# A change to a kernel

A Trainium2 kernel in Tile. Each change is traced through the code before it is run; then its result is given, and at the end why.

## The inputs

From the reference program:

~~~python
D_MODEL = 1024
BATCH = 1
SEQ = 1024
DEPTH = 1
GRID_W = 64
D_MIX = D_MODEL
EPS = 1e-6
CONV_W = 256
CONV_K = 3
NA_HEADS = 4
NA_DH = 64
NA_W = NA_HEADS * NA_DH
NA_KH = 8
NA_KW = 16
GDN_HEADS = 4
GDN_DK = 128
GDN_DV = 128
GDN_W = GDN_HEADS * GDN_DV
GDN_CONV_K = 3
GDN_CHUNK = 64
GDN_QKV = 2 * GDN_HEADS * GDN_DK + GDN_W
IN_SPLITS = (CONV_W, CONV_W, CONV_W, NA_W, NA_W, NA_W, GDN_QKV, GDN_W, 2 * GDN_HEADS, 2 * GDN_HEADS)
D_IN = 3 * CONV_W + 3 * NA_W + GDN_QKV + GDN_W + 4 * GDN_HEADS
N_GROUPS = 4
EXPERTS_PER_GROUP = 8
N_EXPERTS = N_GROUPS * EXPERTS_PER_GROUP
TOP_K = 2
D_EXPERT = 512
MOE_BLOCK = 256
kernel_name = "hybrid_parallel_conv_na_gdn_hmoe_encoder"
~~~

The reference program's inputs, by name, type and shape:

~~~text
x: float32 [1, 1024, 1024]
c: float32 [1, 1024]
norm_mix_w: float32 [1, 1024]
norm_ffn_w: float32 [1, 1024]
w_ada: float32 [1, 1024, 6144]
b_ada: float32 [1, 6144]
w_in: float32 [1, 1024, 3600]
conv_a_w: float32 [1, 3, 256]
na_rpb: float32 [1, 4, 15, 31]
gdn_conv_w: float32 [1, 3, 1536]
gdn_a_log: float32 [1, 2, 4]
gdn_dt_bias: float32 [1, 2, 4]
gdn_norm_w: float32 [1, 128]
w_out: float32 [1, 1024, 1024]
router_group_w: float32 [1, 1024, 4]
router_group_b: float32 [1, 4]
router_expert_w: float32 [1, 1024, 32]
router_expert_b: float32 [1, 32]
expert_w1: float32 [1, 32, 1024, 512]
expert_w3: float32 [1, 32, 1024, 512]
expert_w2: float32 [1, 32, 512, 1024]
final_norm_w: float32 [1024]
~~~

## The kernel

This version passes the check below. Parts that the changes do not touch are left out, as marked.

~~~python
from contextlib import ExitStack
import numpy as np
import concourse.bass as bass
import concourse.tile as tile
from concourse import mybir
F32 = mybir.dt.float32
F32R = mybir.dt.float32r
I32 = mybir.dt.int32
AF = mybir.ActivationFunctionType
OP = mybir.AluOpType
AX = mybir.AxisListType
PSUM = bass.MemoryType.PSUM
P = 128
T = 1024
# ... lines 15 to 30 left out
def _body(ctx, tc, nc, I, O):
    pe, act, dve, pool, sp = nc.tensor, nc.scalar, nc.vector, nc.gpsimd, nc.sync
# ... lines 33 to 43 left out
    M = {n: ident if not i else masks[:, i - 1] if i < 4 else emasks[:, i - 4] for i, n in enumerate(MASKS)}
# ... lines 45 to 47 left out
    def split(hi, lo, src):
        return act.copy(hi, src), dve.tensor_sub(lo, src, hi.bitcast(F32))
    half = const.tile([P, 8], F32, name="half")
    dve.memset(half, -0.5)
    dram = ctx.enter_context(tc.tile_pool(name="dram", bufs=1, space=bass.MemoryType.DRAM))
    def rsqrt_col(dst, src, scale, eps):
        n = src.shape[-1]
        t = small.tile([P, n], F32, name=f"rs{n}", tag=f"rs{n}")
        dve.tensor_scalar(t, src, scale, eps, op0=OP.mult, op1=OP.add)
# ... lines 57 to 75 left out
    qkv_d = dram.tile([12, P, T], F32, name="qkv_d")
# ... lines 77 to 98 left out
    def rounds(*threads, until=None):
        live = list(threads)
        left = list(threads if until is None else until)
        while left:
            for g in list(live):
                if next(g, live) is live:
# ... lines 105 to 111 left out
    def fast(g, n):
        for i, _ in enumerate(g):
# ... lines 114 to 128 left out
    def wload(kind, i, q=sp):
        src = win[kind][i]
        _, nk, n = src.shape
        w = wview(F32, "wr", nk, n)
        q.dma_start(w.rearrange("p k n -> p (k n)"), src.rearrange("p k n -> p (k n)"))
# ... lines 134 to 170 left out
    def x_turn(t, xn, xnT):
        for h in range(2):
# ... lines 173 to 175 left out
            act.copy(xnT[:, 4 * h:4 * h + 4, t % 4 * P:(t % 4 + 1) * P], pt)
# ... lines 177 to 193 left out
    for i in range(2):
        acc = st.tile([P, D], F32, name=f"acc{i}")
        for k in range(KT):
# ... lines 197 to 201 left out
            if i == 0 and k == 2:
                sp.dma_start(iota, I["iota"].to_broadcast([P, P]))
# ... lines 204 to 248 left out
    def tick():
        for g in list(behind):
            if next(g, behind) is behind:
# ... lines 252 to 301 left out
    def tok_first(ws, evac):
        n_ = ws[0][0].shape[-1]
        for ts in ((0, 1, 2), (3,), (4, 5, 6), (7,)):
            pss = [psm.tile([P, 512], F32, name="mm") for t in ts]
            for k in range(KT):
                wh, wl = ws[k // 4]
                for t, ps in zip(ts, pss):
                    for i, (a, b) in enumerate(((hl, wh), (hh, wl), (hh, wh))):
# ... lines 310 to 313 left out
    def zero_fill():
# ... lines 315 to 317 left out
        for c in range(NT):
            sp.dma_start(t_d[c].rearrange("a (p i f) -> (a p) i f", i=8, f=129), zt[:, None, :].to_broadcast([P, 8, 129]))
            yield
    def late_rows():
# ... lines 322 to 332 left out
        for n, (i, h, k, dst, nm) in enumerate(todo):
            c = slice(h * 512, (h + 1) * 512)
# ... lines 335 to 362 left out
    def gates():
        yield from _gates(nc, tc, I, lt, psl, M, ga_sb, par, asc, ones, g_d, ga_d, gb_d, cols, totc)
        for a in range(2):
            p = slice(64 * a, 64 * a + 64)
# ... lines 367 to 369 left out
    def evac_v(t, ps):
        act.copy(v_sb[:, t], ps[:, :256])
        dve.tensor_copy(ga_sb[:, t], ps[:, 256:272])
    def evac_q(hp, h, ps):
        c = slice(h * 512, (h + 1) * 512)
        for j in range(2):
            src = ps[64 * j:64 * j + 64]
            q = qs[2 * hp + j]
            act.activation(q[0:64, c], src, AF.Copy, scale=0.125)
            dve.scalar_tensor_tensor(q[64:128, c], src, 0.125, q[0:64, c].bitcast(F32),
                                     op0=OP.mult, op1=OP.subtract)
    def evac_k(hp, h, ps):
        c = slice(h * 512, (h + 1) * 512)
        for j in range(2):
            src = ps[64 * j:64 * j + 64]
            ka, kb = k1[2 * hp + j], k2[2 * hp + j]
            act.copy(ka[0:64, c], src)
            act.copy(ka[64:128, c], src)
            dve.tensor_sub(kb[0:64, c], src, ka[0:64, c].bitcast(F32))
            dve.tensor_sub(kb[64:128, c], src, ka[0:64, c].bitcast(F32))
    held = {}
# ... lines 391 to 399 left out
    def evac_gq(i, h, ps):
        x = padded(i) if h == 0 else held["x"]
        act.copy(x[:, 1 + h * 512:1 + (h + 1) * 512], ps)
        if h == 1:
# ... lines 404 to 408 left out
            sp.dma_start(qkv_d[i], t1)
    def evac_cc(m, h, ps):
        if h == 0:
            held["cc"] = gx.tile([P, T], F32, name="t1")
        act.copy(held["cc"][:, h * 512:(h + 1) * 512], ps)
# ... lines 414 to 418 left out
    def evac_cb(m, h, ps):
        c = slice(h * 512, (h + 1) * 512)
# ... lines 421 to 453 left out
    def na_scores(hp, b, j, bias, nb, psn):
        inner = 2 <= b <= 5
        nk = 576 if inner else 512
        kn = nk // 2
# ... lines 458 to 460 left out
        for g in range(2):
            kc = slice(rs * 64 + g * kn, rs * 64 + (g + 1) * kn)
            pe.matmul(s[:, g, :kn], qs[h][:, b * P:(b + 1) * P], k1[h][:, kc], start=True, stop=False)
            pe.matmul(s[:, g, :kn], qs[h][:, b * P:(b + 1) * P], k2[h][:, kc], start=False, stop=True)
        pv = nb.tile([P, 576], F32, name="pr")[:, :nk]
        nm = small.tile([P, 1], F32, name="nm")
        dve.tensor_tensor_reduce(out=pv.rearrange("p (a b) -> p a b", a=2), in0=s[:, :, :kn],
# ... lines 468 to 476 left out
    def na_thread(hp, nb, psn):
# ... lines 478 to 481 left out
        for it in todo + [None]:
# ... lines 483 to 487 left out
                cur = it, na_scores(hp, b, j, bias[j], nb, psn)
            yield
            if prev:
                (hp, b, j), (pv, nk, rs) = prev
                nch = (nk + P - 1) // P
                if j == 0:
                    po = psn.tile([P, 2, P], F32, name="po")
                pT = nb.tile([P, 5, P], F32, name="pT")
                pt = psn.tile([P, 4, P], F32, name="pt")
                for c in range(4):
                    pe.transpose(pt[:, c], pv[:, c * P:(c + 1) * P], ident)
                act.copy(pT[:, 0:4], pt)
                if nch == 5:
                    pe.transpose(po[:64, 1], pv[:, 512:576], ident)
                    act.copy(pT[:64, 4], po[:64, 1])
                yield
                for c in range(nch):
                    w = min(P, nk - c * P)
                    pe.matmul(po[64 * j:64 * j + 64, 0], v_sb[:w, rs // 2 + c, (2 * hp + j) * 64:(2 * hp + j + 1) * 64],
                              pT[:w, c], start=c == 0, stop=c == nch - 1)
                if j == 1:
                    yo = nb.tile([P, P], F32, name="yo")
                    act.copy(yo, po[:, 0])
                    sp.dma_start(yc_d[2 + hp, :, b * P:(b + 1) * P], yo)
            prev = cur
            yield
        na_done.append(hp)
    na_ready = []
    def begin(hp):
        def f(ws):
            while len(na_done) < hp:
                yield
            operands()
        return [], f
    def ready(hp):
        def f(ws):
            na_ready.append(hp)
            yield
        return [], f
    def p1():
        gq = [proj_feat(1536 + P * i, evac_gq, i) for i in range(12)]
        return proj(*(g for hp in range(2) for g in (begin(hp), *qk[hp], ready(hp), *gq[6 * hp:6 * hp + 6])))
    nb = nctx.enter_context(tc.tile_pool(name="nb", bufs=2, side="right"))
    psn = nctx.enter_context(tc.tile_pool(name="psn", bufs=1, space=PSUM, side="right"))
    behind += [gates(), zero_fill(), late_rows()]
    rounds(chain(p1(), every=2), chain(na_thread(0, nb, psn), na_thread(1, nb, psn)))
    while behind:
        tick()
    lctx.close()
    nctx.close()
    actx = ctx.enter_context(ExitStack())
    qctx = ctx.enter_context(ExitStack())
    g1p = qctx.enter_context(tc.tile_pool(name="g1p", bufs=1, side="right"))
    gq = qctx.enter_context(tc.tile_pool(name="gq", bufs=2, side="right"))
    psg = qctx.enter_context(tc.tile_pool(name="psg", bufs=2, space=PSUM, side="right"))
    gc = actx.enter_context(tc.tile_pool(name="gc", bufs=2))
    psc = actx.enter_context(tc.tile_pool(name="psc", bufs=3, space=PSUM))
    H4 = [P, 4, P]
    colv = cols.rearrange("p q (d h c) -> p q d h c", d=2, h=4)
    c2v = cc2.rearrange("p (u c) a -> p u c a", c=NT)
    gav, gbv = (x.rearrange("(u s) j -> u (s j)", s=16) for x in (ga_d, gb_d))
    def m4(n):
        return M[n][:, None, :].to_broadcast(H4)
    def b4(ap):
        return ap[:, :, None].to_broadcast(H4)
    def tr4(src, ps):
        p_ = ps.tile(H4, F32, name="g")
        for h in range(4):
            pe.transpose(p_[:, h], src[:, h], ident)
        return p_
    def mm4(lhsT, rhs, ps):
        p_ = ps.tile(H4, F32, name="g")
        for h in range(4):
            pe.matmul(p_[:, h], lhsT[:, h], rhs[:, h], start=True, stop=True)
        return p_
    def dense(ap):
        return bass.AP(tensor=ap.tensor, offset=ap.offset, ap=[[P, P], [HS, 4], [1, P]])
    def blocks(ap):
        return bass.AP(tensor=ap.tensor, offset=ap.offset, ap=[[16 * P + 16, 32], [P, 16], [1, 16]])
    def flat(t):
# ... lines 568 to 581 stand in the diff
        act.activation(R, R, AF.Abs)
        act.activation(R, R, AF.Exp, scale=-1.0)
        m = gq.tile(H4, F32, name="m")
        act.copy(m, R[:, 4:8])
        dve.copy_predicated(m, ui4, R[:, 0:4])
        sq = gq.tile([P, P], F32, name="sq", bufs=1)
        pk = tr4(f[:, 4:8], psg)
        ssk = small.tile([P, 4], F32, name="ssk")
        for h in range(4):
            act.activation(sq, pk[:, h], AF.Square, accum_out=ssk[:, h:h + 1])
        rk = small.tile([P, 4], F32, name="rk")
        rsqrt_col(rk, ssk, 1.0, EPS)
        kn = gq.tile(H4, F32, name="kn")
        dve.tensor_mul(kn, pk, b4(rk))
        sp.dma_start(w_d[c, 3], flat(kn))
        yield
        pq = tr4(f[:, 0:4], psg)
        for h in range(4):
            act.activation(sq, pq[:, h], AF.Square, accum_out=ssq[:, c, h:h + 1])
        yield
        vt = gq.tile(H4, F32, name="vt", bufs=1)
        act.copy(vt, tr4(f[:, 8:12], psg))
        sp.dma_start(w_d[c, 4], flat(vt))
        yield
        kT = gq.tile(H4, F32, name="kT")
        act.copy(kT, tr4(kn, psg))
        sp.dma_start(kn_d[c], flat(kT))
        yield
        pkq = mm4(kT, f[:, 0:4], psg)
        dve.tensor_mul(m, pkq, m)
        sp.dma_start(w_d[c, 2], flat(m))
        yield True
        X, L = R[:, 4:8], R[:, 0:4]
        dve.copy_predicated(L, ui4, X)
        dve.tensor_mul(L, mm4(kT, kT, psg), L)
        for h in range(4):
            dve.tensor_scalar_mul(X[:, h], L[:, h], colv[:, 1, 1, h, c:c + 1])
            dve.tensor_scalar_mul(L[:, h], L[:, h], colv[:, 1, 0, h, c:c + 1])
        dve.copy_predicated(L, ui4, X)
        sp.dma_start(dense(l_d[c, 0]), L)
        yield
        LT = R[:, 4:8]
        act.copy(LT, tr4(L, psg))
# ... lines 625 to 639 stand in the diff
        N = g1p.tile([P, 2, 16, 16], F32, name="N")
        for i, c in enumerate(cs):
            for a in range(2):
                sp.dma_start(N[32 * i:32 * i + 32, a], blocks(l_d[c, a]))
        W = g1p.tile([P, 2, 16, 16], F32, name="W")
        pool.memset(W, 0.0)
        Wf = W.rearrange("p a i j -> p a (i j)")
        pool.memset(Wf[:, :, 0:256:17], 1.0)
        pr = g1p.tile([P, 2, 15, 15], F32, name="prod")
        for i in range(1, 16):
            dve.tensor_tensor(pr[:, :, :i, :i], N[:, :, i, None, :i].to_broadcast([P, 2, i, i]),
                              W[:, :, :i, :i].rearrange("p a j c -> p a c j"), op=OP.mult)
            dve.tensor_reduce(W[:, :, i, :i], pr[:, :, :i, :i], axis=AX.X, op=OP.add)
            if i % 2:
                yield
        pool.memset(Wf[:, 1, 0:256:17], 0.0)
        Z = g1p.tile([P, 2, 16, 16], F32, name="Z")
        pool.tensor_add(Z[:, 0], W[:, 0], W[:, 1].rearrange("p i j -> p j i"))
        pool.tensor_add(Z[:, 1], W[:, 1], W[:, 0].rearrange("p i j -> p j i"))
        for i, c in enumerate(cs):
            for a in range(2):
                sp.dma_start(blocks(t_d[c, a]), Z[32 * i:32 * i + 32, a])
        done_b.update(cs)
        yield
    def prep_c(c):
        while c not in done_b:
            yield
        LT = gc.tile(H4, F32, name="LT")
        sp.dma_start(LT, dense(l_d[c, 1]))
        TT = gc.tile([P, 2, 4, P], F32, name="TT")
        for a in range(2):
            sp.dma_start(TT[:, a], dense(t_d[c, a]))
        yield
        for s in (16, 32, 64):
            BT = gc.tile(H4, F32, name="BT")
            D1 = gc.tile(H4, F32, name="D1")
            D2 = gc.tile(H4, F32, name="D2")
            pool.tensor_mul(BT, LT, m4(f"b{s}"))
            dve.tensor_mul(D1, TT[:, 0], m4(f"m{s}"))
            pool.tensor_mul(D2, TT[:, 1], m4(f"m{s}"))
            yield
            Y = gc.tile(H4, F32, name="Y")
            act.copy(Y, mm4(BT, D1, psc))
            yield
            if s < 64:
                dve.tensor_add(TT[:, 0], mm4(D2, Y, psc), TT[:, 0])
            dve.tensor_add(TT[:, 1], mm4(Y, D2, psc), TT[:, 1])
            yield
        for d, n in ((0, "ui"), (1, "li"))[::1 if c < 4 else -1]:
            to = gc.tile(H4, F32, name="to")
            for h in range(4):
                dve.scalar_tensor_tensor(to[:, h], TT[:, 1, h], colv[:, 2, d, h, c:c + 1], M[n], op0=OP.mult, op1=OP.mult)
            sp.dma_start(w_d[c, d], flat(to))
# ... lines 693 to 706 stand in the diff
    C = P
    mo = ctx.enter_context(tc.tile_pool(name="mo", bufs=1, side="right"))
    run = mo.tile([P, E], F32, name="run")
    dve.memset(run, 0.0)
    tab = mo.tile([P, 2, E], F32, name="tab")
    dve.memset(tab, 0.0)
    pos = mo.tile([P, 2, NT], F32, name="pos")
    eid = mo.tile([P, NT, 2], F32, name="eid")
    slot = mo.tile([P, NT, 2, 2], F32, name="slot")
    ix = mo.tile([P, E], I32, name="ix")
    nov = mo.tile([P, E], F32, name="nov")
    oend = mo.tile([P, E], F32, name="oend")
    novi = mo.tile([1, 1], I32, name="novi")
    bt = mo.tile([P, 1], F32, name="bt")
    oacc = mo.tile([P, NT, 4, P], F32, name="oacc")
    rows4 = oacc.rearrange("p (i t) h q -> p i (t h q)", i=4)
    g2row = rows4[:, 3]
    vctx = ctx.enter_context(ExitStack())
    vp = vctx.enter_context(tc.tile_pool(name="vp", bufs=1, side="right"))
    psr = vctx.enter_context(tc.tile_pool(name="psr", bufs=2, space=PSUM, side="right"))
    S = [None, None]
    at = [-1, -1]
    def visits(d):
        for s in range(NT):
            c = s if d == 0 else 7 - s
            while c not in done_c:
                yield
            u = lambda h: (d * 4 + h) * NT + c
            wd = []
            for i, n in ((4, "v"), (d, "t"), (3, "k"), (2, "m")):
                w = vp.tile(H4, F32, name=f"w{n}{d}")
                sp.dma_start(flat(w), w_d[c, i])
                wd.append(w)
            wv, wt, wk, wm = wd
            pool.tensor_mul(wm, wm, m4("li" if d else "ui"))
            if s:
                kT = vp.tile(H4, F32, name=f"k{d}")
                sp.dma_start(flat(kT), kn_d[c])
                qT = vp.tile(H4, F32, name=f"q{d}")
                sp.dma_start(qT, qkv_d[0:4, :, c * P:(c + 1) * P].rearrange("i p t -> p i t"))
                pk = mm4(kT, S[d], psr)
                for h in range(4):
                    dve.scalar_tensor_tensor(wv[:, h], pk[:, h], cols[:, 5, u(h):u(h) + 1], wv[:, h],
                                             op0=OP.mult, op1=OP.add)
                yield
                pq = mm4(qT, S[d], psr)
                o = oacc[:, c]
                for h in range(4):
                    qc = cols[:, 3, u(h):u(h) + 1]
                    if s < 4:
                        act.activation(o[:, h], pq[:, h], AF.Copy, scale=qc)
                    else:
                        dve.scalar_tensor_tensor(o[:, h], pq[:, h], qc, o[:, h], op0=OP.mult, op1=OP.add)
                yield
            vn = vp.tile(H4, F32, name=f"vn{d}")
            pv = mm4(wt, wv, psr)
            act.copy(vn, pv)
            if s < NT - 1:
                vd = vp.tile(H4, F32, name=f"vd{d}")
                dve.tensor_mul(vd, pv, b4(colv[:, 4, d, :, c]))
                yield
                pd = mm4(wk, vd, psr)
                if s == 0:
                    S[d] = vp.tile(H4, F32, name=f"S{d}")
                    act.copy(S[d], pd)
                else:
                    for h in range(4):
                        dve.scalar_tensor_tensor(S[d][:, h], S[d][:, h], totc[:, u(h):u(h) + 1], pd[:, h],
                                                 op0=OP.mult, op1=OP.add)
                yield
            pa = mm4(wm, vn, psr)
            if s == 0:
                act.copy(oacc[:, c], pa)
            else:
                dve.tensor_add(oacc[:, c], pa, oacc[:, c])
            at[d] = s
            yield
    vis = [visits(0), visits(1)]
    g1row = wp.tile([P, D], F32, name="g1row", bufs=1)
    sp.dma_start(g1row, g1_d.to_broadcast([P, D]))
# ... lines 787 to 806 left out
    dump("qkv", qkv_d)
# ... lines 808 to 821 left out
    sp.dma_start(gnw, I["gdn_nw"].to_broadcast([P, P]))
# ... lines 823 to 827 left out
    def row_loads():
        act.dma_start(a2row, a2_d.to_broadcast([P, D]))
        act.dma_start(b2row, b2_d.to_broadcast([P, D]))
        act.dma_start(rw, I["router_w"].rearrange("(k p) n -> p k n", p=P))
        act.dma_start(rb, I["router_b"].to_broadcast([P, 36]))
    def mixed(xt, k0, yh, yl, h):
        cs = slice(h * 512, (h + 1) * 512)
# ... lines 835 to 841 left out
        dve.tensor_add(xt[:, cs], po, xt[:, cs])
# ... lines 843 to 849 left out
    def route(c, i, lg, wq):
        def r(name, n=1, own=True):
            return wq.tile([P, n], F32, name=f"{name}{i}") if own else wqs.tile([P, n], F32, name=name)
        def first(w, src, mx, rev):
            m = r("m")
            dve.scalar_tensor_tensor(w, src, mx, rev, op0=OP.is_equal, op1=OP.mult)
# ... lines 856 to 866 left out
        dve.scalar_tensor_tensor(em.rearrange(g8, g=4), gw_[:, :, None].to_broadcast([P, 4, 8]), -1e30,
# ... lines 868 to 913 left out
    def first_half():
        for i, c in enumerate(order):
            tk = slice(c * P, (c + 1) * P)
            yc = fp.tile(H4, F32, name="fc", bufs=FB)
            sp.dma_start(yc, yc_d[:, :, tk].rearrange("k p t -> p k t"))
            xt = x2[c] = rc.tile([P, D], F32, name="x2", bufs=5)
            sp.dma_start(xt, I["x"][tk])
            yh, yl = (fp.tile(H4, F32R, name=n, bufs=FB) for n in ("fh", "fl"))
            cp = act.copy(yh, yc)
# ... lines 923 to 945 left out
    def second_half(c, i, wq):
        tk = slice(c * P, (c + 1) * P)
        z = wq.tile(H4, F32, name=f"z{i}")
        sp.dma_start(flat(z), z_d[c])
        pool.tensor_mul(z, z, gnw[:, None, :].to_broadcast(H4))
        while c not in started or min(at) < max(c, 7 - c):
            yield
        sq = wq.tile([P, P], F32, name=f"h{i}")
# ... lines 954 to 967 left out
        yh, yl = (wq.tile(H4, F32R, name=f"{n}{i}") for n in ("yh", "yl"))
# ... lines 969 to 972 left out
        for h in range(2):
            cs = slice(h * 512, (h + 1) * 512)
# ... lines 975 to 977 left out
            sp.dma_start(x2_d[tk, cs], xt[:, cs])
            act.activation(flat(z), xt[:, cs], AF.Square, accum_out=ss[:, h:h + 1])
# ... lines 980 to 982 left out
    def norm_route(c, i, wq):
        tk = slice(c * P, (c + 1) * P)
# ... lines 985 to 989 left out
        for h in range(2):
            cs = slice(h * 512, (h + 1) * 512)
            dve.scalar_tensor_tensor(xn[:, cs], xt[:, cs], rs, a2row[:, cs], op0=OP.mult, op1=OP.mult)
            (dve if c in order[-2:] else pool).tensor_add(xn[:, cs], xn[:, cs], b2row[:, cs])
        sp.dma_start(xn_d[tk], xn)
# ... lines 995 to 997 left out
        for g in range(2):
            pt = (psh or psw).tile(H4, F32, name="ht", bufs=2 if psh else 1)
            for j in range(4):
                pe.transpose(pt[:, j], xn[:, (4 * g + j) * P:(4 * g + j + 1) * P], ident)
            hT.append(wq.tile(H4, F32, name=f"hT{g}{i}"))
            act.copy(hT[g], pt)
            yield
        pl = psw.tile(H4, F32, name="ht")
# ... lines 1006 to 1011 left out
        if "x2" in O:
            sp.dma_start(O["lg"][:, c], lg)
            sp.dma_start(O["x2"][tk], xt)
            sp.dma_start(O["hf"][tk], xn)
# ... lines 1016 to 1029 left out
    def load_tile(src, q=sp):
        w = big_tile()
        flying.append(q.dma_start(w.rearrange("p k n -> p (k n)"), src).ins)
# ... lines 1033 to 1035 left out
    def load(src, q=sp):
        loaded.append(load_tile(src, q))
# ... lines 1038 to 1062 left out
    def prefetch():
# ... lines 1064 to 1075 left out
        sp.dma_start(g2row, g2_d.to_broadcast([P, D]))
    def together(*gs):
        live = list(gs)
        while live:
            for g in list(live):
                if next(g, live) is live:
# ... lines 1082 to 1119 left out
    def by_size():
# ... lines 1121 to 1131 left out
        act.copy(tabT, tt)
# ... lines 1133 to 1144 left out
        pe.matmul(ps[:, :E], ie.to_broadcast([E, P]), pm, start=True, stop=True)
# ... lines 1146 to 1159 left out
        pe.matmul(ps[:, :E], kc.to_broadcast([E, P]), ident[:E, :E], start=True, stop=True)
# ... lines 1161 to 1186 left out
    class Block:
# ... lines 1188 to 1211 left out
        def gated(self, n):
            if self.both:
                self.hc = ex.tile([P, KT, P], F32, name="xl").rearrange("p (i k) f -> p i k f", i=2)
                for i in range(2):
                    act.copy(self.hc[:, i].rearrange("p k f -> p (k f)"), self.hs[i])
# ... lines 1217 to 1242 left out
        def y(self, w, g):
            if g == 0 and self.yo is None:
# ... lines 1245 to 1261 left out
    def out_on_chip(b, weights, yo, hot, x2t):
        ys = []
        for g in range(2):
            b.y(weights(), g)
            yh, yl = (ex.tile([P, 512], F32R, name=n, tag="xh xl".split()[i]) for i, n in enumerate(("yh", "yl")))
# ... lines 1267 to 1276 left out
    def slots_of(ebs, ob):
# ... lines 1278 to 1282 left out
        for i, eb in enumerate(ebs):
            dve.tensor_scalar(on, eid, eb, None, op0=OP.is_equal)
            dve.tensor_mul(sl[:, :, :, i], slot, on[:, :, :, None].to_broadcast([P, NT, 2, 2]))
# ... lines 1286 to 1318 left out
    for p in range(E):
        places_.append([])
        for i, o in enumerate(range(0, room_of(p), C)):
# ... lines 1322 to 1332 left out
    def hidden(bs, weights, between=iter(())):
# ... lines 1334 to 1343 left out
        for n, b in enumerate(bs):
# ... lines 1345 to 1370 left out
    for p, bs in enumerate(places_):
# ... lines 1372 to 1376 left out
        if p == E - 2:
# ... lines 1378 to 1380 left out
            for i, b in enumerate(pair):
                b.yo = pyo[64 * i:64 * i + b.n]
        if p == E - 1:
            x2t = [big_tile() for _ in range(4)]
            fnw = big_tile().rearrange("p k n -> p (k n)")[:, :D]
            sp.dma_start(fnw, I["final_w"].to_broadcast([P, D]))
            hots = big_tile(F32R)
            for i, b in enumerate(pair):
# ... lines 1389 to 1398 left out
        for n, b in enumerate(bs):
            b.t(n)
    for i, xt in enumerate(x2t):
# ... lines 1402 to 1426 left out
    with tc.For_i(0, nv):
        sp.dma_start(g2row, g2_d.to_broadcast([P, D]))
# ... lines 1429 to 1444 left out
def _gates(nc, tc, I, gp, ps, M, ga_sb, par, asc, ones, g_d, ga_d, gb_d, cols, totc):
    pe, act, dve, pool, sp = nc.tensor, nc.scalar, nc.vector, nc.gpsimd, nc.sync
# ... lines 1447 to 1450 left out
    for t0 in range(0, NT, 4):
# ... lines 1452 to 1454 left out
        act.copy(gT[:, t0 * P:(t0 + 4) * P].rearrange("p (a b) -> p a b", a=4), pt)
# ... lines 1456 to 1517 left out
    cs = gp.tile([P, 4, 16], F32, name="cs")
    gv = g.rearrange("p (b j) -> p b j", j=16)
    f, r = slice(0, 64), slice(64, 128)
    dve.tensor_copy(cs[f, :, 0:1], gv[f, :, 0:1])
    dve.tensor_copy(cs[r, :, 15:16], gv[r, :, 15:16])
    for j in range(1, 16):
        if j % 5 == 0:
            yield
        dve.tensor_add(cs[f, :, j:j + 1], cs[f, :, j - 1:j], gv[f, :, j:j + 1])
        i = 15 - j
        dve.tensor_add(cs[r, :, i:i + 1], cs[r, :, i + 1:i + 2], gv[r, :, i:i + 1])
    yield
    off = gp.tile([P, 4], F32, name="off")
    dve.tensor_copy(off[f, 1:2], cs[f, 0, 15:16])
    dve.tensor_copy(off[r, 2:3], cs[r, 3, 0:1])
    for j in (1, 2):
        dve.tensor_add(off[f, j + 1:j + 2], off[f, j:j + 1], cs[f, j, 15:16])
        dve.tensor_add(off[r, 2 - j:3 - j], off[r, 3 - j:4 - j], cs[r, 3 - j, 0:1])
    Gv = G.rearrange("p (b j) -> p b j", j=16)
    dve.tensor_copy(Gv[f, 0], cs[f, 0])
    dve.tensor_copy(Gv[r, 3], cs[r, 3])
    for j in range(1, 4):
        dve.tensor_scalar(Gv[f, j], cs[f, j], off[f, j:j + 1], None, op0=OP.add)
        dve.tensor_scalar(Gv[r, 3 - j], cs[r, 3 - j], off[r, 3 - j:4 - j], None, op0=OP.add)
# ... lines 1542 to 1582 left out
    pe.matmul(tb, tot.to_broadcast([P, P]), M["ident"].rearrange("p (u a) -> p u a", a=2)[:, :, 0],
# ... lines 1584 to 1602 left out
def prep(i):
# ... lines 1604 to 1630 left out
    for i, n in enumerate(("expert_w1", "expert_w3")):
# ... lines 1632 to 1662 left out
    I = {k: nc.dram_tensor(k, v.shape, mybir.dt.from_np(v.dtype), kind="ExternalInput").ap()
         for k, v in arrays.items()}
# ... lines 1665 to 1669 left out
~~~

## The check

Each version is built for the chip and then run in the instruction-level simulator with its race detector on. The run must end, and the outputs must be finite and agree with the reference within bounds. A version can fail by a data race, a semaphore race, a deadlock, NaN or inf, wrong values, a read of memory that it has not written, or a refusal by the build. The simulator fills memory that was never written with NaN and refuses most reads of bytes that still belong to an earlier tile. Tile gives a tile its slot at its first write; tiles of one tag take their slots in the order in which the code first writes them, while other ready work may be reordered; a deadlock over slots is found when the kernel is built. The race detector takes semaphore waits and drains, with what follows from them, as order. Queue order serves between TensorE's matmuls and transposes, except in the row-tile case below; on another engine it does not order a compute instruction's write after an earlier compute instruction's read, whatever the distance. It also counts as data races, when nothing orders them, two engines on one PSUM bank and 32-partition quadrant, reads included; two matmuls from different row tiles of one tiling mode into one bank and quadrant; and two Pool instructions in which different Q7 cores both read or both write the same 16 partitions, the cores being counted from each operand's start partition. A wait on an engine's compute instruction covers its earlier compute instructions. Most reads of SBUF or PSUM bytes last written under another tensor's name are refused, padding included.

## Change 1, to the kernel above

~~~diff
--- before.py
+++ after.py
@@ -568,14 +568,15 @@
         return t.rearrange("p h t -> p (h t)")
     ui4 = M["ui"].bitcast(I32)[:, None, :].to_broadcast(H4)
     done_a, done_b, done_c = set(), set(), set()
-    def prep_load(c, d):
-        tk = slice(c * P, (c + 1) * P)
+    def prep_rows(c, d):
         f = gq.tile([P, 12, P], F32, name=f"f{d}", bufs=1)
-        sp.dma_start(f, qkv_d[:, :, tk].rearrange("i p t -> p i t"))
-        R = gq.tile([P, 8, P], F32, name=f"R{d}")
+        sp.dma_start(f, qkv_d[:, :, c * P:(c + 1) * P].rearrange("i p t -> p i t"))
+        return f
+    def prep_gates(c, d):
+        R = gq.tile([P, 8, P], F32, name=f"R{d}", bufs=1)
         for a, src in ((0, gav), (1, gbv)):
-            sp.dma_start(R[64 * a:64 * a + 64], src[:, tk][None].to_broadcast([64, 8, P]))
-        return f, R
+            sp.dma_start(R[64 * a:64 * a + 64], src[:, c * P:(c + 1) * P][None].to_broadcast([64, 8, P]))
+        return R
     def prep_a(c, f, R):
         Rv = R.rearrange("p u (a j) -> p u a j", a=2)
         dve.tensor_tensor(Rv, Rv, c2v[:, :, c, :, None].to_broadcast([P, 8, 2, 64]), op=OP.subtract)
@@ -625,15 +626,16 @@
         sp.dma_start(dense(l_d[c, 1]), LT)
         done_a.add(c)
         yield
-    def prep_as(cs):
-        d = cs[0] // 7
-        nxt = prep_load(cs[0], d)
+    def prep_as(d, cs):
+        f, R = prep_rows(cs[0], d), prep_gates(cs[0], d)
         for i, c in enumerate(cs):
-            f, R = nxt
+            nxt = None
             for n in prep_a(c, f, R):
                 if n and i + 1 < len(cs):
-                    nxt = prep_load(cs[i + 1], d)
+                    nxt = prep_rows(cs[i + 1], d)
                 yield
+            if nxt is not None:
+                f, R = nxt, prep_gates(cs[i + 1], d)
     def prep_b(cs):
         while not done_a.issuperset(cs):
             yield
@@ -693,14 +695,13 @@
         done_c.add(c)
         yield
     halves = (0, 7, 1, 6, 2, 5, 3, 4)
-    lo, up = (0, 1, 2, 3), (7, 6, 5, 4)
     conv = [g for m in range(2) for g in (proj_feat(256 + P * m, evac_cc, m), proj_feat(512 + P * m, evac_cx, m),
                                           proj_feat(P * m, evac_cb, m))]
     zs = [proj_tok(g, evac_z(g)) for g in range(2)]
     inverses = chain(prep_b((0, 7, 1, 6)), prep_b((2, 5, 3, 4)))
     prj = proj(*conv, *zs, q=act)
     pcs = [chain(*(prep_c(c) for c in halves[i::2])) for i in range(2)]
-    pas = [prep_as(lo), prep_as(up)]
+    pas = [prep_as(d, cs) for d, cs in enumerate(((0, 6, 3), (7, 2, 4), (1, 5)))]
     rounds(*pas, prj, *pcs, inverses, until=[*pas, inverses])
     qctx.close()
     E = 32
~~~

### Trace

1. The diff, in order.
 - Hunk 1: `prep_load` becomes `prep_rows` (tile `f{d}`, bufs=1, `[P,12,P]`, read from `qkv_d`) and `prep_gates` (tile `R{d}`, `[P,8,P]`, read from `gav`/`gbv`). `R{d}` goes from the pool's 2 slots to 1.
 - Hunk 2: `prep_as(d, cs)` takes its index `d` as an argument. The next rows are prefetched at the `yield True`; the gates are loaded after `prep_a` ends.
 - Hunk 3: `lo, up` go. `pas` becomes three generators over (0,6,3), (7,2,4), (1,5), with d = 0, 1, 2. New tags are `f2` and `R2`. The tags `m`, `sq`, `kn`, `vt`, `kT` in `gq` and `g` in `psg` are now shared by three threads.

2. Hunk 1, space. An `f` slot is 12·128·4 = 6144 B per partition and an `R` slot 8·128·4 = 4096 B. Before: 2·6144 + 4·4096 = 28672 B. After: 3·6144 + 3·4096 = 30720 B. Growth is 2048 B; the total of the side cannot be formed from the printed lines, so space stays open but small. PSUM pools are unchanged.

3. Hunk 1, indices. `qkv_d[:, :, c * P:(c + 1) * P]` and `src[:, c * P:(c + 1) * P]` equal the earlier `tk` slices. The 64-partition halves `R[64 * a:64 * a + 64]` are filled for a = 0 and 1, so all 128 partitions are written under the name read later. This closes.

4. Hunk 2, loop by hand for d=0, cs=(0,6,3).
 - First trip: f=rows(0), R=gates(0). `prep_a` yields None several times, then True once after `sp.dma_start(w_d[c, 2], flat(m))`. There i+1 = 1 < 3, so nxt=rows(6).
 - After the generator ends, `f, R = nxt, prep_gates(cs[i + 1], d)` gives gates(6).
 - Middle trip: the same with 3.
 - Last trip: i+1 = 3 is not < 3, nxt stays None, and no gates are loaded.
 For d=2, cs=(1,5), the second trip ends likewise.

 Does rows(6) in the one slot of `f0` collide with a live f? The last read of f is `pkq = mm4(kT, f[:, 0:4], psg)`, written before `yield True`; the slot then waits only on that earlier work. Does gates(6) collide with R? The last use of R is the store of `LT` into `l_d[c, 1]`, written before `prep_a` ends. Both close.

5. Hunk 3, coverage. The union of the three tuples is {0,6,3,7,2,4,1,5}, all eight chunks once. `prep_b((0, 7, 1, 6))` waits on `done_a`, which three threads now fill: 0, 7 and 1 by the first trips, 6 by a second trip; the later group needs 2, 5, 3, 4, and 3 and 4 come in third trips. No chunk is left out, so the generators themselves end.

6. Hunk 3, shared tags. Code order comes from `rounds(*pas, prj, ...)`, which steps each live generator in turn; its left-out lines are its tail. The first segment of `prep_a`, up to its first yield, is wholly printed. Call the threads 0, 1, 2 with chunks 0, 7, 1. Round 1 writes, per thread: m, sq, `pk = tr4(f[:, 4:8], psg)`, four Square activations into `sq` reading `pk`, then `dve.tensor_mul(kn, pk, b4(rk))`. Round 2 writes `pq = tr4(f[:, 0:4], psg)` and four more Squares into the same `sq`.

7. How long does each tile live? `sq = gq.tile([P, P], F32, name="sq", bufs=1)` has one slot. sq0's last accessors are the Squares of pq0 in round 2, so sq1's first write waits for pq0's Squares. sq2's waits for pq1's Squares in turn. Tag `g` in `psg` has two slots of `[P,4,P]` fp32, 2048 B, one bank each. Its order of first writes in the code is pk0, pk1, pk2, pq0, pq1, pq2.

8. Run with the former two threads. The order is pk0, pk1, pq0, pq1. pk0's Squares use sq0 and the kn0 product frees its bank. pk1 holds the other bank, waiting for sq1. pq0 takes pk0's bank, its Squares finish sq0, sq1 becomes free, and pk1 drains. Two banks and one `sq` suffice exactly.

9. Run with three threads.
 - pk0 takes bank A, pk1 bank B.
 - pk0's Squares run in sq0, kn0 is formed, and A is freed.
 - pk1's Squares need sq1, whose slot is held by sq0 until pq0's Squares.
 - The next first write of tag `g` in code order is pk2, which needs only f2 and `ident`. It takes A.
 - pk2's Squares need sq2, which follows sq1.
 - pq0 comes after pk2 and needs a bank. A is held by pk2 and B by pk1.
 So: pq0 waits for a bank; the banks wait for Squares into sq1 and sq2; sq1 waits for sq0's release; sq0 waits for pq0. The cycle is closed.

10. Can reordering break it? Could pq0 be written before pk2? First writes of one tag keep the code's order, so no. Could pk1 drain without sq1? Its release needs all its accessors, among them `act.activation(sq, pk[:, h], AF.Square, accum_out=...)`, and kn1 also needs rk from ssk. It could not. Nor does the other printed work (`prj`, `pcs`, `inverses`) free a `psg` bank: `prep_c` uses `psc`, and `prep_b` waits on `done_a`.

11. Other places, briefly. `m` and `kn` have two slots by the pool and three first writers in round 1, with m0 live until `w_d[c, 2]` and kn0 until `tr4(kn, psg)`. Thread 2's kn2 would thus wait on thread 0's later segment, a further hold on pk2's bank. No unordered access or unwritten read appears in the new loads: Tile tracks each through its tile.

12. Weighing: the cycle over `sq` (one slot) and `g` (two banks) arises on every schedule in the first two rounds. It would be met while slots are assigned, before any simulation. Data races or wrong values have no printed support. The forecast is a slot deadlock found when the kernel is built.

Verdict before the run: it deadlocks (chance of passing: 4 in 100).

### Result

The version deadlocked.

~~~text
DeadlockException: Deadlock detected!
Tile W_4131 (needed by I-4132, InstMemset from kernel.py::647) is waiting for a slot of tag 'W' (without tag= or offset=, a tile's tag is its name) of pool 'g1p' (bufs=1); all of that tag's slots are held by W_3833.
Tile sq_3239 (needed by I-3246, InstActivation from kernel.py::592) is waiting for a slot of tag 'sq' (without tag= or offset=, a tile's tag is its name) of pool 'gq' (bufs=1); all of that tag's slots are held by sq_3210.
Tile g_3303 (needed by I-3304, InstMatmult from kernel.py::556) is waiting for a slot of tag 'g' (without tag= or offset=, a tile's tag is its name) of pool 'psg' (bufs=2); all of that tag's slots are held by g_3240, g_3269.
Tile f0_3405 (needed by I-3406, InstDMACopy from kernel.py::573) is waiting for a slot of tag 'f0' (without tag= or offset=, a tile's tag is its name) of pool 'gq' (bufs=1); all of that tag's slots are held by f0_3199.
Tile f1_3414 (needed by I-3415, InstDMACopy from kernel.py::573) is waiting for a slot of tag 'f1' (without tag= or offset=, a tile's tag is its name) of pool 'gq' (bufs=1); all of that tag's slots are held by f1_3228.
Tile f2_3423 (needed by I-3424, InstDMACopy from kernel.py::573) is waiting for a slot of tag 'f2' (without tag= or offset=, a tile's tag is its name) of pool 'gq' (bufs=1); all of that tag's slots are held by f2_3257.
Tile R0_3516 (needed by I-3517, InstDMACopy from kernel.py::578) is waiting for a slot of tag 'R0' (without tag= or offset=, a tile's tag is its name) of pool 'gq' (bufs=1); all of that tag's slots are held by R0_3201.
Tile R1_3543 (needed by I-3544, InstDMACopy from kernel.py::578) is waiting for a slot of tag 'R1' (without tag= or offset=, a tile's tag is its name) of pool 'gq' (bufs=1); all of that tag's slots are held by R1_3230.
[cut]
~~~

## Trying a fix

Step 9 found this fault. g_3303 is pq0; its holders g_3240 and g_3269 are pk1 and pk2. sq_3239 is sq1, held by sq_3210, sq0. The printed f and R waits follow from it; the message is cut. A repair must free sq before the yield.

~~~diff
--- before.py
+++ after.py
@@ -598,4 +598,5 @@
         yield
         pq = tr4(f[:, 0:4], psg)
+        sq = gq.tile([P, P], F32, name="sq", bufs=1)
         for h in range(4):
             act.activation(sq, pq[:, h], AF.Square, accum_out=ssq[:, c, h:h + 1])
@@ -608,12 +609,11 @@
         act.copy(kT, tr4(kn, psg))
         sp.dma_start(kn_d[c], flat(kT))
-        yield
         pkq = mm4(kT, f[:, 0:4], psg)
         dve.tensor_mul(m, pkq, m)
         sp.dma_start(w_d[c, 2], flat(m))
-        yield True
         X, L = R[:, 4:8], R[:, 0:4]
         dve.copy_predicated(L, ui4, X)
         dve.tensor_mul(L, mm4(kT, kT, psg), L)
+        yield True
         for h in range(4):
             dve.tensor_scalar_mul(X[:, h], L[:, h], colv[:, 1, 1, h, c:c + 1])
~~~

Each sq now ends within its segment. A hidden cycle is mended too: kT2 would wait for kT0, whose last product stood behind pkq2, which reads kT2. All uses of kT now share one segment. While pk2 waits for kn0, the other bank carries pq0 through tr4(kn0), which frees it; m2 follows pkq0. The patch adds no bytes; the change's own 2048 B and left-out lines remain the risk. Chance of passing: 80 in 100.

The patched version passed the check.

The pass confirms that the patch cures the fault: three threads and one `sq` slot now fit. It was not run on a chip. "A repair must free sq before the yield" is too strong: an `sq` slot per thread would break that cycle too. The hunks about `kT` were not tested alone, so that second cycle is argued, not shown. In the code's order they give up some interleaving of the threads, and the prefetch of `f` is written after the product of `kT` with itself.

## Why change 1 failed

The rule that decides the case is the check's: tiles of one tag are first written in the code's order, and each slot is given at the first write. The slot counts are in the code. Two threads protected the earlier kernel: the first `pq` came third in tag `g` and took the bank that the first `pk` had freed.

On a chip. The build stops while the instructions are being ordered, so no program exists and nothing reaches a chip.

The trace in hindsight. The forecast was right. Step 9 decided it, with steps 7 and 10 behind it, and the message bears out the two central waits.

Step 6 leaned on the unprinted end of `rounds`, and its "wholly printed" segment calls `rsqrt_col`, whose body is partly left out. Step 10 took `prj` as not using `psg` without its whole body. The result is what those readings predict.

Step 11 named the hold on kn2, but that hold closes no cycle alone: the patched version passes with two `kn` slots. The step left out `kT`, which also has two slots for three threads. The total in step 2 is still not printed, but the patched version adds no tile space and passed, so the growth of 2048 B fits.

To carry over. When a change alters how generators interleave over shared tile tags, or how many slots those tags have, write out the first writes of each tag in round order and check that every tile held across a yield can be released with the slots of all the tags it needs.
